# A change to a kernel

A Trainium2 kernel in Tile. Each change is traced through the code before it is run; then its result is given, and at the end why.

## The inputs

From the reference program:

~~~python
D_MODEL = 1024
BATCH = 1
SEQ = 1024
DEPTH = 1
MEM_LEN = 256
EPS = 1e-6
GLA_HEADS = 4
GLA_DK = 64
GLA_DV = 128
GLA_RANK = 16
GLA_TAU = 16.0
GLA_CHUNK = 64
SWA_HEADS = 8
SWA_KV_HEADS = 2
SWA_DH = 64
WINDOW = 128
REL_BUCKETS = 32
REL_MAX_DIST = 128
CROSS_HEADS = 4
CROSS_DH = D_MODEL // CROSS_HEADS
D_FF = 2816
CONV_WIDTH = 3
GLA_KW = GLA_HEADS * GLA_DK
GLA_VW = GLA_HEADS * GLA_DV
SWA_QW = SWA_HEADS * SWA_DH
SWA_KVW = SWA_KV_HEADS * SWA_DH
D_MIX = GLA_VW + SWA_QW
IN_SPLITS = (GLA_KW, GLA_KW, GLA_VW, GLA_VW, GLA_RANK, SWA_QW, SWA_KVW, SWA_KVW)
D_IN = 2320
kernel_name = "hybrid_gla_swa_parallel_heads"
_drawn_inputs = setup_inputs
def setup_inputs(seed: int = 0) -> dict:
    key = jax.random.key(seed)
    ks = jax.random.split(key, 24)
    f32 = jnp.float32
    def nrm(k, shape, scale):
        return jax.random.normal(k, shape, f32) * scale
    def gain(k, shape):
        return 1.0 + 0.02 * jax.random.normal(k, shape, f32)
    return {
        "x": nrm(ks[0], (BATCH, SEQ, D_MODEL), 1.0),
        "mem": nrm(ks[1], (BATCH, MEM_LEN, D_MODEL), 1.0),
        "norm_mix": gain(ks[2], (DEPTH, D_MODEL)),
        "w_in": nrm(ks[3], (DEPTH, D_MODEL, D_IN), D_MODEL ** -0.5),
        "w_alpha": nrm(ks[4], (DEPTH, GLA_RANK, GLA_KW), GLA_RANK ** -0.5),
        "b_alpha": nrm(ks[5], (DEPTH, GLA_KW), 0.1),
        "gla_gain": gain(ks[6], (DEPTH, GLA_DV)),
        "rel_bias": nrm(ks[7], (REL_BUCKETS, SWA_HEADS), 0.5),
        "sinks": nrm(ks[8], (DEPTH, SWA_HEADS), 0.5),
        "w_out": nrm(ks[9], (DEPTH, D_MIX, D_MODEL), D_MIX ** -0.5),
        "norm_cross": gain(ks[10], (DEPTH, D_MODEL)),
        "norm_mem": gain(ks[11], (DEPTH, D_MODEL)),
        "w_q_c": nrm(ks[12], (DEPTH, D_MODEL, D_MODEL), D_MODEL ** -0.5),
        "w_k_c": nrm(ks[13], (DEPTH, D_MODEL, D_MODEL), D_MODEL ** -0.5),
        "w_v_c": nrm(ks[14], (DEPTH, D_MODEL, D_MODEL), D_MODEL ** -0.5),
        "w_o_c": nrm(ks[15], (DEPTH, D_MODEL, D_MODEL), D_MODEL ** -0.5),
        "norm_ffn": gain(ks[16], (DEPTH, D_MODEL)),
        "w_up": nrm(ks[17], (DEPTH, D_MODEL, 2 * D_FF), D_MODEL ** -0.5),
        "conv_w": nrm(ks[18], (DEPTH, CONV_WIDTH, 2 * D_FF), CONV_WIDTH ** -0.5),
        "conv_b": nrm(ks[19], (DEPTH, 2 * D_FF), 0.01),
        "w_down": nrm(ks[20], (DEPTH, D_FF, D_MODEL), D_FF ** -0.5),
        "norm_final": gain(ks[21], (D_MODEL,)),
    }
def setup_inputs(seed=0):
    import zlib
    import numpy as np
    out = dict(_drawn_inputs(seed))
    spreads = {}
    factors = {'norm_mix': 3.032,
     'b_alpha': 2.792,
     'gla_gain': 6.208,
     'sinks': 28.939,
     'norm_cross': 8.0,
     'norm_mem': 8.0,
     'norm_ffn': 12.017,
     'conv_b': 24.029,
     'norm_final': 7.523}
    for name, (base, spread) in spreads.items():
        noise = np.random.default_rng([zlib.crc32(name.encode()), seed]).standard_normal(out[name].shape)
        drawn = base * np.exp(spread * noise) if base else spread * noise
        out[name] = __import__('jax').numpy.asarray(drawn.astype(out[name].dtype))
    for name, factor in factors.items():
        out[name] = (out[name] * factor).astype(out[name].dtype)
    return out
~~~

## The kernel

This version passes the check below. Parts that the changes do not touch are left out, as marked.

~~~python
import itertools
import math
from contextlib import ExitStack, contextmanager
import numpy as np
import concourse.bass as bass
import concourse.tile as tile
from concourse import mybir
from concourse.masks import make_identity
F32 = mybir.dt.float32
F32R = mybir.dt.float32r
BF16 = mybir.dt.bfloat16
I32 = mybir.dt.int32
AF = mybir.ActivationFunctionType
ALU = mybir.AluOpType
PSUM = bass.MemoryType.PSUM
DRAM = bass.MemoryType.DRAM
P = 128
T = 1024
D = 1024
NT = T // P
NK = D // P
MEM = 256
# ... lines 23 to 26 left out
NREL = 383
NW = 6
NPLAIN = 2
AHEAD = 2
# ... lines 31 to 44 left out
class Layer:
# ... lines 46 to 62 left out
    def stage(self, shape=(P, NK, P)):
        return self.wnew("st", shape, F32, 3)
# ... lines 65 to 73 left out
    def bank(self, role):
        return self.psum.tile([P, 512], F32, name=self.name("ps" + role), tag=role, bufs=self.roles[role])
    def split(self, src, hi, lo, gain=None):
        nc = self.nc
        if gain is None:
            h = nc.scalar.copy(out=hi, in_=src)
            l = nc.vector.tensor_tensor(out=lo, in0=src, in1=hi.bitcast(F32), op=ALU.subtract)
        else:
            h = nc.scalar.mul(out=hi, in_=src, mul=gain)
            l = nc.vector.scalar_tensor_tensor(out=lo, in0=src, scalar=gain, in1=hi.bitcast(F32),
                                               op0=ALU.mult, op1=ALU.subtract)
        return h, l
    def load(self, pieces, shape=(P, NK, P), alloc=None, parts=1, gains=None):
        st = self.fetch(pieces, shape)
        if gains is not None:
            self.nc.vector.tensor_tensor(out=st, in0=st, in1=gains.unsqueeze(2).to_broadcast(list(shape)),
                                         op=ALU.mult)
# ... lines 91 to 93 left out
        for c in range(0, shape[1], n):
            self.split(st[:, c:c + n], hi[:, c:c + n], lo[:, c:c + n])
        return hi, lo
    def fetch(self, pieces, shape=(P, NK, P)):
        st = self.stage(shape)
        for dst, src in pieces:
            self.fetched = self.nc.sync.dma_start(out=dst(st), in_=src)
        return st
    @staticmethod
    def columns(w, c0):
        return [(lambda t: t, w.rearrange("(kt p) c -> p kt c", p=P)[:, :, c0:c0 + P])]
    def load_cols(self, w, c0, gains=None):
        return self.load(self.columns(w, c0), gains=gains)
    def mm3(self, out, lh, ll, rh, rl, start, stop):
        mm = self.nc.tensor.matmul
        mm(out, lhsT=lh, rhs=rh, start=start, stop=False)
        mm(out, lhsT=lh, rhs=rl, start=False, stop=False)
        mm(out, lhsT=ll, rhs=rh, start=False, stop=stop)
    def proj_t(self, w, act, evac, order=range(NK), role="F"):
        hi, lo = w
        order = list(order)
        for h in range(2):
# ... lines 116 to 119 left out
            evac(slice(512 * h, 512 * h + 512), ps)
# ... lines 121 to 127 left out
    def rsqrt_steps(self, dst, ssq, n, width):
# ... lines 129 to 132 left out
        def guess():
            nc.vector.tensor_scalar(out=v, in0=ssq, scalar1=1.0 / n, scalar2=EPS, op0=ALU.mult, op1=ALU.add)
            nc.scalar.activation(out=t, in_=v, func=AF.Ln)
            nc.scalar.activation(out=y, in_=t, func=AF.Exp, scale=-0.5)
        def newton():
            nc.vector.tensor_tensor(out=t, in0=y, in1=y, op=ALU.mult)
            nc.vector.tensor_tensor(out=t, in0=t, in1=v, op=ALU.mult)
            nc.vector.tensor_scalar(out=t, in0=t, scalar1=-0.5, scalar2=1.5, op0=ALU.mult, op1=ALU.add)
            nc.vector.tensor_tensor(out=dst, in0=y, in1=t, op=ALU.mult)
        return guess, newton
    def sumsq(self, src, acc, n):
        junk = self.const.tile([P, T], BF16, name=self.name("junk"), tag="junk", bufs=1)
        self.nc.scalar.activation(out=junk[:, :n], in_=src, func=AF.Square, accum_out=acc)
    def broadcast_rows(self, cols, bc, halves=(0, 1), role="O"):
        nc = self.nc
        for h in halves:
            ps = self.bank(role)
            for i in range(4):
                nc.tensor.matmul(ps[:, i * P:(i + 1) * P], rhs=self.ident, start=True, stop=True,
                                 lhsT=cols[:, 4 * h + i:4 * h + i + 1].to_broadcast([P, P]))
            nc.scalar.copy(out=bc[:, 512 * h:512 * h + 512], in_=ps)
    def rstd_half(self, r, sq, half):
        ps = self.bank("O")
        for i in range(4 * half, 4 * half + 4):
            self.nc.tensor.matmul(ps[:, i:i + 1], lhsT=sq[:, i * P:(i + 1) * P], rhs=self.ones[:, 0:1],
                                  start=True, stop=True)
        sl = slice(4 * half, 4 * half + 4)
# ... lines 160 to 169 left out
    def act_set(self, s, after):
        with self.tc.issue_after(after.ins):
            self.nc.scalar.preload_act_table_set(s)
    def constants(self):
# ... lines 174 to 179 left out
        rows = [("norm_mix", a["norm_mix"], 8), ("norm_mem", a["norm_mem"], 8), ("norm_cross", a["norm_cross"], 8),
                ("norm_ffn", a["norm_ffn"], 8), ("gla_gain", a["gla_gain"], 1), ("conv_b", a["conv_b"], 44),
# ... lines 182 to 185 left out
        self.vec_at = 0
    def vectors(self, group, new, queue):
        nc, base = self.nc, self.vec_at
        v = new("vrows", [P, P], bufs=2)
        at = 0
        for nm, src, n in group:
            queue.dma_start(out=v[at:at + n, :], in_=src.rearrange("o (n p) -> (o n) p", p=P))
            self.col[nm] = base + at
            at += n
        ps = self.bank("O")
        nc.tensor.transpose(ps[:, :at], v[:at, :], self.ident[:at, :at])
        nc.vector.tensor_copy(out=self.vec[:, base:base + at], in_=ps[:, :at])
# ... lines 198 to 209 stand in the diff
        return self.vec[:, c:c + n]
    def v(self, nm, i=0):
        c = self.col[nm] + i
        return self.vec[:, c:c + 1]
    def swa_bias(self, new):
        nc, a = self.nc, self.a
        oh = new("prob", [BUCKETS + 1, NREL], bufs=4)
        nc.sync.dma_start(out=oh, in_=a["onehot"])
        rel = self.small("rel", [BUCKETS + 1, 8], bufs=1)
        nc.vector.memset(rel[BUCKETS:BUCKETS + 1], NEG)
        nc.sync.dma_start(out=rel[:BUCKETS], in_=a["rel_bias"])
        ps = self.bank("O")
# ... lines 222 to 227 left out
        for g in range(2):
            hs = slice(4 * g, 4 * g + 4)
            nc.sync.dma_start(out=skew[hs].rearrange("h (q i) -> h q i", i=NREL),
                              in_=line[hs].unsqueeze(1).to_broadcast([4, P, NREL]))
        src = skew[:, 127:127 + P * (NREL - 1)].rearrange("h (q i) -> q h i", i=NREL - 1)
        self.bias = [new("bias", [P, 4, 256], bufs=2) for _ in range(2)]
        for g in range(2):
            nc.sync.dma_start(out=self.bias[g], in_=src[:, 4 * g:4 * g + 4, 0:256])
# ... lines 236 to 245 left out
        nc.vector.tensor_scalar(out=self.nsink, in0=self.sink, scalar1=-1.0, scalar2=None, op0=ALU.mult)
# ... lines 247 to 263 left out
        parts = [[new("wg", [P, 3, MEM], F32R, 8) for _ in range(2)] for _ in range(3)]
# ... lines 265 to 275 left out
    def memory_parts(self, new):
# ... lines 277 to 281 left out
        weights, banks, keys = {}, [], []
        def room():
            return new("la", [P, 2, 512], F32R, 2)
        def save(t, src, ds, part):
            def high():
                nc.scalar.copy(out=t[:, 0], in_=src)
            def low():
                nc.vector.tensor_tensor(out=t[:, 1], in0=src, in1=t[:, 0].bitcast(F32), op=ALU.subtract)
                for q, d in enumerate(ds):
                    dst = d.rearrange("p (s x m) -> p s x m", s=2, x=2)[:, :, part]
                    nc.gpsimd.dma_start(out=dst, in_=t[:, :, q * MEM:(q + 1) * MEM].bitcast(F32))
            return high, low
        def prepare(n):
            if n < 8:
                c, k = 2 * (n // 4), 2 * (n % 4)
                shape, pieces = (P, 2, 512), [(lambda t: t, wv[:, k:k + 2, 256 * c:256 * c + 512])]
            else:
                shape, pieces = (P, NK, P), self.columns(a["w_k_c"][0], (n - 8) * P)
            st = self.fetch(pieces, shape)
            def high():
                weights[n] = self.wslot("wh", shape), self.wslot("wl", shape)
                nc.scalar.copy(out=weights[n][0], in_=st)
            def low():
                nc.vector.tensor_tensor(out=weights[n][1], in0=st, in1=weights[n][0].bitcast(F32), op=ALU.subtract)
            return high, low
        def multiply(n):
            wh, wl = weights.pop(n)
            if n < 8:
                c, k = 2 * (n // 4), 2 * (n % 4)
                if k == 0:
                    banks[:] = [self.bank("O") for _ in range(2)]
                for i in range(2):
                    tk = slice(i * P, (i + 1) * P)
                    for q in range(2):
                        self.mm3(banks[i], mh[k + q][:, tk], ml[k + q][:, tk], wh[:, q], wl[:, q], k + q == 0,
                                 k + q == NK - 1)
                if k < NK - 2:
                    return []
                (h0, l0), (h1, l1) = (save(room(), banks[i], (v_d[c], v_d[c + 1]), i) for i in range(2))
# ... lines 321 to 334 left out
    def load_row(self, i, keep, new):
        t = keep("gr", (P, T), bufs=4) if i < 4 else new("prob", (P, T), bufs=4)
        self.nc.sync.dma_start(out=t, in_=self.a["x"][0, i * P:(i + 1) * P, :])
        return t
    def save_x(self, new):
        self.xt_d = self.dram.tile([NK, P, T], F32, name="xt_d")
        for k, (hi, lo) in enumerate(self.x):
            for h in range(2):
                sl = slice(512 * h, 512 * h + 512)
# ... lines 344 to 346 left out
    def row_weights(self, cols, ks=range(NK), alloc=None):
# ... lines 348 to 351 left out
        for g in range(ks.start, ks.stop, step):
            m = min(step, ks.stop - g)
            pieces, at = [], 0
            for c0, c in cols:
                pieces.append((lambda t, at=at, c=c: t[:, :, at:at + c], w[:, g:g + m, c0:c0 + c]))
                at += c
# ... lines 358 to 361 left out
    def row_tile(self, i, weights, evac, role="F"):
        n, hs, ls = weights
        ps = self.bank(role)
        tk = slice(i * P, (i + 1) * P)
        for k, (xh, xl) in enumerate(self.x):
            self.mm3(ps[:, :n], xh[:, tk], xl[:, tk], hs[k], ls[k], k == 0, k == NK - 1)
        evac(i, ps)
    def rows_a(self, keep, new):
        nc = self.nc
        self.ga = keep("ga", [P, NT, 16])
        self.sv = new("sv", [P, NT, P])
        self.gva = keep("gva", [P, NT, P])
        def evac(i, ps):
            r = self.rstd[:, i:i + 1]
            nc.scalar.mul(out=self.ga[:, i], in_=ps[:, 0:16], mul=r)
            for d, c in ((self.sv, 16), (self.gva, 144)):
                nc.vector.tensor_scalar(out=d[:, i], in0=ps[:, c:c + P], scalar1=r, scalar2=None, op0=ALU.mult)
# ... lines 379 to 381 left out
        def load_weights(k0, k1):
            st, at = self.stage((P, k1 - k0, n)), 0
            for c0, c in cols:
                nc.sync.dma_start(out=st[:, :, at:at + c], in_=w[:, k0:k1, c0:c0 + c])
                at += c
            return st
        hs, ls = [None] * NK, [None] * NK
        def split_weights(st, k0, k1):
            hi, lo = (self.wslot("w", (P, k1 - k0, n)) for _ in range(2))
            for k in range(k0, k1):
                hs[k], ls[k] = hi[:, k - k0], lo[:, k - k0]
                self.split(st[:, k - k0], hs[k], ls[k], self.v("norm_mix", k))
        xr = [self.load_row(0, keep, new)]
        st = [load_weights(0, 3), load_weights(3, 6)]
        xr.append(self.load_row(1, keep, new))
        st.append(load_weights(6, 8))
        xr += [self.load_row(i, keep, new) for i in range(2, NT)]
# ... lines 399 to 404 left out
        def transposed(i, k):
            tk = slice(i * P, (i + 1) * P)
            ps = self.bank("S").rearrange("p (k t) -> p k t", k=4)
            for q in range(4):
                nc.tensor.transpose(ps[:, q], xr[i][:, (k + q) * P:(k + q + 1) * P], self.ident)
            self.split(ps, xh[:, k:k + 4, tk], xl[:, k:k + 4, tk])
# ... lines 411 to 414 left out
        def products(ps, i, ks):
            tk = slice(i * P, (i + 1) * P)
            for k in ks:
                self.mm3(ps[:, :n], xh[:, k, tk], xl[:, k, tk], hs[k], ls[k], k == 0, k == NK - 1)
        e = mybir.EngineType
        with self.tc.manual_schedule(engines={e.PE, e.DVE, e.Activation}):
            transposed(0, 0)
            split_weights(st[0], 0, 3)
            transposed(0, 4)
            for i in range(NT):
                ps = self.bank("FO"[i % 2])
                cuts = (0, 3, 6, NK) if i == 0 else (0, NK)
                for k0, k1 in zip(cuts, cuts[1:]):
                    if i == 0 and k0:
                        split_weights(st[k0 // 3], k0, k1)
# ... lines 430 to 440 left out
    def rows_b(self, new, weights, between):
        n, hs, ls = weights
        self.gvb = [new("gvb", [P, 2, 384], bufs=4) for _ in range(NT // 2)]
        def part(ps, i, ks):
            tk = slice(i * P, (i + 1) * P)
# ... lines 446 to 462 left out
    def gla_v(self, i, h):
        return self.gva[:, i] if h == 0 else self.gvb[i // 2][:, i % 2, P * (h - 1):P * h]
    def gate_silu(self, after):
        with self.tc.issue_after(after.ins):
            for t in self.gr:
                last = self.nc.scalar.activation(out=t, in_=t, func=AF.Silu)
        self.act_set(EXP_LN, last)
    def cols_in(self, t, w, scale):
        for _ in self.cols_parts(t, w, scale):
            pass
        return t
    def cols_parts(self, t, w, scale):
        hi, lo = w
        for h in range(2):
            sl = slice(512 * h, 512 * h + 512)
            ps = self.bank("F")
# ... lines 479 to 481 left out
            self.nc.vector.scalar_tensor_tensor(out=t[:, sl], in0=ps, scalar=scale, in1=self.rstd_bc[:, sl],
                                                op0=ALU.mult, op1=ALU.mult)
            yield
    def cols_gla(self, keep):
        w = self.a["w_in"][0]
        self.gk, self.gq, self.gr = [], [], []
        first = [self.load_cols(w, 256, self.mix_gains(0, NK))]
        def parts():
            for tiles, tag, c0, n, scale in ((self.gk, "gk", 256, 2, 1.0), (self.gq, "gq", 0, 2, 0.125),
                                             (self.gr, "gr", 1024, 4, 1.0)):
                for t in range(n):
                    dst = keep(tag, bufs=n)
                    tiles.append(dst)
                    weights = first.pop(0) if first else None
                    if weights is None and tiles is self.gk:
                        with self.tc.issue_after(self.masked.ins):
                            weights = self.load_cols(w, c0 + P * t, self.mix_gains(0, NK))
                    elif weights is None:
                        weights = self.load_cols(w, c0 + P * t, self.mix_gains(0, NK))
                    yield from self.cols_parts(dst, weights, scale)
# ... lines 502 to 511 left out
    def gla_gates(self, keep, new):
# ... lines 513 to 520 left out
        nc.vector.tensor_tensor(out=wal[64:96], in0=wf[64:96], in1=wal[64:96].bitcast(F32), op=ALU.subtract)
# ... lines 522 to 526 left out
        nc.vector.tensor_tensor(out=gs[:, :, 32:48], in0=self.ga, in1=gs[:, :, 0:16].bitcast(F32), op=ALU.subtract)
        at = new("prob", [96, T], F32R, 4)
        halves = [slice(0, 512), slice(512, 1024)]
        for h in range(2):
            ps = self.bank("S")
            for i in range(4):
                nc.tensor.transpose(ps[:96, i * P:(i + 1) * P], gs[:, 4 * h + i].bitcast(F32), self.ident)
            nc.vector.tensor_copy(out=at[:, halves[h]], in_=ps[:96])
        self.la = [keep("gr", bufs=4) for _ in range(2)]
        self.b = [keep("gr", bufs=4) for _ in range(2)]
# ... lines 537 to 539 left out
        for t in range(2):
            e = new("prob", [P, T], bufs=4)
            for sl in halves:
                ps = self.bank("S")
                nc.tensor.matmul(ps, lhsT=wal[:, t * P:(t + 1) * P], rhs=at[:, sl], start=True, stop=True)
# ... lines 545 to 547 left out
                nc.vector.scalar_tensor_tensor(out=self.la[t][:, sl], in0=ps, scalar=0.0, in1=e[:, sl], op0=ALU.min,
                                               op1=ALU.subtract)
            nc.vector.tensor_tensor_scan(out=self.b[t], data0=run, data1=self.la[t], initial=0.0, op0=ALU.mult,
# ... lines 551 to 554 left out
    def gla_decay_keys(self, keep):
        nc = self.nc
        self.ke = keep("ke", [P, 4, 2, 256])
        for t in range(2):
            b, d = self.chunks(self.b[t]), self.la[t]
            nc.vector.tensor_tensor(out=self.chunks(d), in0=b[:, :, 63:64].to_broadcast([P, 16, 64]), in1=b,
                                    op=ALU.subtract)
            nc.scalar.activation(out=d, in_=d, func=AF.Exp, scale=1.0 / 16)
            nc.vector.tensor_tensor(out=d, in0=d, in1=self.gk[t], op=ALU.mult)
            en = self.ke[:, 2 * t:2 * t + 2].rearrange("p g i c -> p (g i c)")
            nc.scalar.activation(out=en, in_=self.b[t], func=AF.Exp, scale=-1.0 / 16)
            nc.vector.tensor_tensor(out=self.gk[t], in0=self.gk[t], in1=en, op=ALU.mult)
# ... lines 567 to 574 left out
    def gla_decay_queries(self, keep):
        nc = self.nc
        self.dec = keep("dec", [P, 2, 16])
        for t in range(2):
# ... lines 579 to 581 left out
            nc.vector.tensor_tensor(out=self.gq[t], in0=self.gq[t], in1=eb, op=ALU.mult)
    def swa_fill(self, keep):
        columns = self.cols_gla(keep)
        def parts():
            for n in range(16):
                if n == 4:
                    self.gla_decay_keys(keep)
                elif n in (6, 7):
                    for g in (2 * n - 12, 2 * n - 11):
                        self.gla_key_rows(g)
                elif n == 8:
                    self.gla_decay_queries(keep)
                next(columns)
                yield
        return parts()
    def gla(self, new, prepare, multiply):
        nc = self.nc
        mixes = self.swa_mix()
        high, low, out = {}, {}, {}
        def weights(*parts):
            for n in parts:
                high[n], low[n] = prepare(n)
                if 6 <= n < 14:
                    with self.tc.issue_after(self.fetched.ins):
                        next(mixes)
        def splits(*parts):
            weights(*parts)
            for n in parts:
                high[n]()
                low[n]()
        def parts(*which):
            for n in which:
                out[n] = multiply(n)
        def read(n):
            for f in out[n]:
# ... lines 617 to 623 stand in the diff
        with self.tc.manual_schedule(engines={mybir.EngineType.DVE, mybir.EngineType.Activation}):
            splits(0, 1, 2)
            sums, pa = self.gla_state_sums(0), self.gla_attention(0)
            states = self.gla_states(0, state, sums, new)
            self.gla_mask(pa)
            parts(0, 1)
            splits(3, 4)
            po = self.gla_products(0, states)
            sums, pa = self.gla_state_sums(2), self.gla_attention(2)
            parts(2, 3)
            r, newton = self.gla_norm(po, new)
            states = self.gla_states(2, states[4], sums, new, newton)
            o = self.gla_scaled(po, r, new)
            self.gla_mask(pa)
            splits(5)
            gated = self.gla_gated(0, o, new)
            po = self.gla_products(2, states)
            sums, pa = self.gla_state_sums(4), self.gla_attention(4)
            read(3)
            self.gla_split(0, gated)
            parts(4, 5)
            weights(6)
            r, newton = self.gla_norm(po, new, high[6])
            states = self.gla_states(4, states[4], sums, new, newton)
            o = self.gla_scaled(po, r, new)
            low[6]()
            self.gla_mask(pa)
            splits(7)
            gated = self.gla_gated(2, o, new)
            parts(6, 7)
            self.gla_split(2, gated)
            splits(8, 9)
            po = self.gla_products(4, states)
            sums, pa = self.gla_state_sums(6), self.gla_attention(6)
            read(7)
            parts(8, 9)
            weights(10)
            r, newton = self.gla_norm(po, new, high[10])
            states = self.gla_states(6, states[4], sums, new, newton)
            o = self.gla_scaled(po, r, new)
            low[10]()
            self.gla_mask(pa)
            read(8)
            read(9)
            splits(11)
            gated = self.gla_gated(4, o, new)
            parts(10, 11)
            splits(12)
            parts(12)
            read(10)
            self.gla_split(4, gated)
            splits(13)
            read(11)
            po = self.gla_products(6, states)
            splits(14)
            parts(13, 14)
            weights(15)
            read(12)
            r, newton = self.gla_norm(po, new, high[15])
            low[15]()
            newton()
            read(13)
            o = self.gla_scaled(po, r, new)
            parts(15)
            read(14)
            read(15)
            gated = self.gla_gated(6, o, new)
            self.gla_split(6, gated)
        for u in range(2):
# ... lines 693 to 696 left out
    def gla_state_sums(self, i):
        ps = [self.bank("S").rearrange("p (q t v) -> p q t v", q=2, t=2) for _ in range(2)]
        for q in range(2):
            for t in range(2):
                for c, p in ((0, 0), (1, 1), (0, 1), (1, 0)):
                    h = 2 * t + p
                    self.nc.tensor.matmul(ps[c][64 * p:64 * p + 64, q, t],
                                          lhsT=self.ke[64 * c:64 * c + 64, i // 2, q, 64 * h:64 * h + 64],
                                          rhs=self.gla_v(i + q, h)[64 * c:64 * c + 64], start=True, stop=True)
        return ps
    def gla_states(self, i, state, ps, new, between=None):
        nc = self.nc
        states = [state]
        for n in range(4):
            if n == 2 and between:
                between()
            nxt = new("S", [P, 2, P], bufs=5)
            for t in range(2):
                nc.vector.scalar_tensor_tensor(out=nxt[:, t], in0=state[:, t],
                                               scalar=self.dec[:, t, 2 * i + n:2 * i + n + 1],
                                               in1=ps[n % 2][:, n // 2, t], op0=ALU.mult, op1=ALU.add)
            state = nxt
            states.append(nxt)
# ... lines 720 to 736 stand in the diff
        mm = self.nc.tensor.matmul
# ... lines 738 to 753 stand in the diff
        nc = self.nc
        ssq = self.small("gssq", [P, 8])
        for p in range(2):
            sq = new("lse", [P, 512], bufs=2).rearrange("p (n v) -> p n v", n=4)
            nc.scalar.activation(out=sq, in_=po[p], func=AF.Square)
            nc.vector.tensor_reduce(out=ssq[:, 4 * p:4 * p + 4], in_=sq, axis=mybir.AxisListType.X, op=ALU.add)
        if after:
            after()
        r = self.small("grs", [P, 8])
        guess, newton = self.rsqrt_steps(r, ssq, P, 8)
        guess()
        return r, newton
    def gla_scaled(self, po, r, new):
        o = [new("o", [P, 4, P], bufs=2) for _ in range(2)]
        for n in range(4):
            for p in range(2):
                self.scaled = self.nc.scalar.mul(out=o[p][:, n], in_=po[p][:, n], mul=r[:, 4 * p + n:4 * p + n + 1])
        return o
    def gla_gated(self, i, o, new):
        nc = self.nc
        tk = slice(i * P, (i + 2) * P)
        gated = []
        for u in range(2):
            pt = self.bank("S").rearrange("p (t q) -> p t q", t=2)
            for t in range(2):
# ... lines 779 to 787 stand in the diff
        sl = slice((i % 4) * P, (i % 4 + 2) * P)
        for u in range(2):
            hi, lo = self.og[u][i // 4]
            self.split(gated[u], hi[:, :, sl], lo[:, :, sl])
    def swa(self, new, fill):
        nc = self.nc
        self.ow_d = self.dram.tile([2, 2, 2, P, T], F32, name="ow_d")
        with self.tc.manual_schedule(engines={mybir.EngineType.PE}):
            probs, last = self.swa_softmax(0, new)
            for b in range(NT):
                done = probs
                if b < NT - 1:
                    probs, last = self.swa_softmax(b + 1, new)
                next(fill)
                pts = self.swa_transposed(b, done, new)
                next(fill)
                self.swa_values(b, pts, new)
        return last
# ... lines 806 to 809 left out
    def swa_softmax(self, b, new):
        nc = self.nc
        q = slice(b * P, (b + 1) * P)
        k0, nk = self.swa_keys(b)
        off = 256 - nk
        ps = [[self.bank("S").rearrange("p (t k) -> p t k", t=2) for _ in range(2)] for _ in range(2)]
        for u in range(2):
            for t in range(2):
                for g in range(2):
                    pr = slice(64 * g, 64 * g + 64)
                    nc.tensor.matmul(ps[u][g][:, t, :nk], lhsT=self.sq[2 * u + t][pr, q], rhs=self.sk[pr, k0:k0 + nk],
                                     start=True, stop=True)
        probs = []
        for u in range(2):
# ... lines 824 to 834 left out
            us = slice(4 * u, 4 * u + 4)
            nc.vector.scalar_tensor_tensor(out=nm, in0=mx, scalar=-1.0, in1=self.nsink[:, us], op0=ALU.mult,
                                           op1=ALU.min)
            den = self.small("den", [P, 4])
            for n in range(4):
                last = nc.scalar.activation(out=prob[:, n, :nk], in_=prob[:, n, :nk], func=AF.Exp,
# ... lines 841 to 843 left out
            last = nc.scalar.activation(out=es, in_=es, func=AF.Exp)
            nc.vector.tensor_tensor(out=den, in0=den, in1=es, op=ALU.add)
            nc.vector.reciprocal(out=den, in_=den)
            for n in range(4):
                nc.vector.tensor_scalar(out=prob[:, n, :nk], in0=prob[:, n, :nk], scalar1=den[:, n:n + 1],
                                        scalar2=None, op0=ALU.mult)
            probs.append(prob)
        return probs, last
    def swa_transposed(self, b, probs, new):
        nc = self.nc
        out = []
        for j in range(self.swa_keys(b)[1] // P):
            for g in range(2):
                pp = self.bank("S").rearrange("p (n q) -> p n q", n=4)
# ... lines 858 to 864 left out
    def swa_values(self, b, pts, new):
# ... lines 866 to 868 left out
        po = self.bank("O")
        for j in range(nb):
            for g in range(2):
                nc.tensor.matmul(po[64 * g:64 * g + 64], lhsT=self.sv[:, k0 // P + j, 64 * g:64 * g + 64],
                                 rhs=pts[2 * j + g], start=j == 0, stop=j == nb - 1)
        ow = [new("pts", [P, 512], F32R, 9) for _ in range(2)]
        self.split(po, *ow)
        for s, t in enumerate(ow):
            for u in range(2):
                dst = self.ow_d[s, u, b // 4].rearrange("p (t q) -> p t q", t=2)[:, :, (b % 4) * P:(b % 4 + 1) * P]
                src = t[:, 256 * u:256 * u + 256].bitcast(F32).rearrange("p (t q) -> p t q", t=2)
                nc.gpsimd.dma_start(out=dst, in_=src)
# ... lines 881 to 889 left out
    def mix_out(self, new, hcnew, o8):
        nc, a = self.nc, self.a
        tt = nc.vector.tensor_tensor
        sub, add = ALU.subtract, ALU.add
        t0, t1 = slice(0, 512), slice(512, 1024)
# ... lines 895 to 898 left out
        parts = {}
        ss = self.bc_tile("ss")
        def block(n, q, src):
# ... lines 902 to 904 left out
            self.split(src, hi, lo)
            self.qa.setdefault(n, []).append((hi, lo))
        for j in range(NK):
            c = slice(j * P, (j + 1) * P)
# ... lines 909 to 1011 left out
        tiles = {n: [[new("sx", [P, 2, 512], F32R, 12) for _ in range(2)] for _ in range(2)] for n in ("s2", "s1", "s4")}
        for n, at, sl in (("s1", 4, slice(512, 1024)), ("s2", 0, slice(512, 1024)), ("s4", 4, slice(0, 512))):
# ... lines 1014 to 1020 left out
    def query_weights(self, h, new, b22=None):
# ... lines 1022 to 1028 left out
    def query_pair(self, weights, order, banks, tmp, o8, between=iter(())):
        nc, mm = self.nc, self.nc.tensor.matmul
# ... lines 1031 to 1037 left out
        ps, first = {}, order[1] == "4"
# ... lines 1039 to 1082 left out
    def scores(self, q, kt, g):
        ps = self.bank("S").rearrange("p (i k) -> p i k", i=2)
        for i in range(2):
            tk = slice((2 * g + i) * P, (2 * g + i + 1) * P)
# ... lines 1087 to 1089 left out
    def softmax(self, ps, g, cpnew):
# ... lines 1091 to 1094 left out
        pr = cpnew("cp", [P, 2, MEM], bufs=3)
# ... lines 1096 to 1103 left out
    def queries(self, new, tmp, cpnew, kvnew, o8):
        nc = self.nc
        q_d = self.dram.tile([2, 2, 2, P, T], F32, name="q_d")
        keep = lambda: kvnew("kt", [P, 2, 2, MEM], F32R)
        weights = self.query_weights(2, new, keep())
        sums = self.query_sums(new)
# ... lines 1110 to 1130 left out
    def cross(self, new, cpnew, o8, hcnew, q, q_d, probs, kt):
        nc, a = self.nc, self.a
        self.oc = []
        kts, vms, parts = {0: kt}, {}, {}
# ... lines 1135 to 1143 left out
        def transposed(h, g):
            if (h, g // 2) not in parts:
                parts[h, g // 2] = [new("pt", [P, 2, 512], F32R, 4) for _ in range(2)]
            pt = self.bank("TO"[g % 2]).rearrange("p (k q) -> p k q", k=2)
            pr = probs.pop((h, g))
# ... lines 1149 to 1198 left out
        first = self.out_first(plain, o8, lambda tag, shape, bufs: cpnew("cp", shape, bufs=3))
# ... lines 1200 to 1208 left out
        weights = self.out_weights(1, new)
# ... lines 1210 to 1213 left out
        for _ in early:
            pass
        for _ in middle():
# ... lines 1217 to 1247 left out
        for _ in range(2):
# ... lines 1249 to 1273 left out
    def out_pair(self, j, weights, h, tmp, role, order, between):
        nc = self.nc
        tt, mm = nc.vector.tensor_tensor, nc.tensor.matmul
# ... lines 1277 to 1280 left out
        at = dict(zip(order, (0, 1, 0, 2, 0, 2, 0) if j == 1 else (0, 1, 2, 0, 1, 2, 0)))
# ... lines 1282 to 1326 left out
    def cross_out(self, new, tmp, o8, weights, bc):
# ... lines 1328 to 1331 left out
        last = NK // 2 - 1
# ... lines 1333 to 1377 left out
        between = {0: lambda: self.rstd_half(rf, self.ss, 0), 1: lambda: next(g), 2: lambda: self.rstd_half(rf, self.ss, 1),
# ... lines 1379 to 1410 left out
        for to, t, of, u in ((x1, t1, x0, t1), (x0, t1, x0, t0), (x0, t0, x1, t1), (x1, t0, x0, t0)):
# ... lines 1412 to 1415 left out
        for n, half in which:
# ... lines 1417 to 1425 left out
    def up_plain(self, w, new, us=None):
# ... lines 1427 to 1440 left out
    def block_weights(self, w, cg, cv, wnew, halves, t14_first=False, by_dma=False):
        nc = self.nc
        tt = nc.vector.tensor_tensor
        src = w.rearrange("(kt p) c -> p kt c", p=P)
# ... lines 1445 to 1448 left out
        def parts(t, slot):
            hi, lo = slot(), slot()
            self.parted, _ = self.split(t, hi, lo)
            return [(hi[:, c:c + 4], lo[:, c:c + 4]) for c in range(0, t.shape[1], 4)]
# ... lines 1453 to 1536 left out
    def ffn_up(self, j, us, new):
# ... lines 1538 to 1540 left out
        last = nc.scalar.activation(out=yg, in_=yg, func=AF.Silu)
# ... lines 1542 to 1544 left out
    def down_loads(self, pre, hcnew):
# ... lines 1546 to 1551 left out
        def fetch(x, key, k, tile, count):
            x[key][k:k + count] = [tile[:, q] for q in range(count)]
            if x is a:
                src = self.g_d[n * key[1] + k:n * key[1] + k + count, :, 512 * key[0]:512 * key[0] + 512]
                src = src.rearrange("k p t -> p k t")
            else:
                src = self.a["w_down"][0, (n * key[0] + k) * P:(n * key[0] + k + count) * P,
# ... lines 1559 to 1573 left out
    def ffn_down(self, pre, hcnew):
        nc, n = self.nc, NJ // 2
        tt = nc.vector.tensor_tensor
        sub, add, mult = ALU.subtract, ALU.add, ALU.mult
# ... lines 1578 to 1586 left out
        def operand(src, new=None):
# ... lines 1588 to 1593 left out
        def product(ps, left, right, first, before=(), later=(), ops=(), tail=1, end=None):
            lows = {}
            def step(i, k, g, w):
                tk = slice(i * P, (i + 1) * P)
# ... lines 1598 to 1666 left out
        def finish(t, r, done, dc, todo, tc, queue=nc.gpsimd):
            def one():
# ... lines 1669 to 1710 left out
        def s1(k):
            mark = lows[max(k, AHEAD)]
# ... lines 1713 to 1727 left out
        before = [snapshot(x[i], c22[i], 4 + i, 1) for i in range(4)]
# ... lines 1729 to 1779 left out
    def run(self):
# ... lines 1781 to 1784 left out
        with xs:
            self.xnew = xs.enter_context(self.pool("xpool", "right"))
            with self.pool("keep") as keep:
                psums.enter_context(self.banks(F=2, S=4, O=2))
                self.constants()
                with self.pool("p1") as new:
# ... lines 1791 to 1800 left out
                    first = self.row_weights([(640, 384)], range(4))
# ... lines 1802 to 1819 left out
        with self.banks(F=3, S=3, T=1, O=1):
# ... lines 1821 to 1833 left out
            with self.pool("a", "right") as anew, self.pool("u", "right") as new, ExitStack() as wxs:
                with o8s:
                    with sqs:
# ... lines 1837 to 1839 left out
                        plain, first = self.plain_weights(1, hcnew), plain
# ... lines 1841 to 1890 left out
~~~

## The check

Each version is built for the chip and then run in the instruction-level simulator with its race detector on. The run must end, and the outputs must be finite and agree with the reference within bounds. A version can fail by a data race, a semaphore race, a deadlock, NaN or inf, wrong values, a read of memory that it has not written, or a refusal by the build. The simulator fills memory that was never written with NaN and refuses most reads of bytes that still belong to an earlier tile. Tile gives a tile its slot at its first write; tiles of one tag take their slots in the order in which the code first writes them, while other ready work may be reordered; a deadlock over slots is found when the kernel is built. The race detector takes semaphore waits and drains, with what follows from them, as order. Queue order serves between TensorE's matmuls and transposes, except in the row-tile case below; on another engine it does not order a compute instruction's write after an earlier compute instruction's read, whatever the distance. It also counts as data races, when nothing orders them, two engines on one PSUM bank and 32-partition quadrant, reads included; two matmuls from different row tiles of one tiling mode into one bank and quadrant; and two Pool instructions in which different Q7 cores both read or both write the same 16 partitions, the cores being counted from each operand's start partition. A wait on an engine's compute instruction covers its earlier compute instructions. Most reads of SBUF or PSUM bytes last written under another tensor's name are refused, padding included.

## Change 1, to the kernel above

~~~diff
--- before.py
+++ after.py
@@ -198,12 +198,13 @@
         self.vec_at += at
     def masks(self, keep):
         nc = self.nc
-        m = keep("mask", [P, P], F32)
-        self.mask_att = keep("mask_att", [P, P], I32)
+        m = keep("mask", [P, 64], F32)
+        self.mask_att = keep("mask_att", [P, 64], I32)
         nc.gpsimd.memset(m, 1.0)
-        nc.gpsimd.memset(m[0:64, 64:128], 0.0)
-        nc.gpsimd.affine_select(out=m, in_=m, pattern=[[1, P]], compare_op=ALU.is_ge, fill=0.0, base=0,
-                                channel_multiplier=-1)
+        for c in range(2):
+            half = m[64 * c:64 * c + 64]
+            nc.gpsimd.affine_select(out=half, in_=half, pattern=[[1, 64]], compare_op=ALU.is_ge, fill=0.0, base=0,
+                                    channel_multiplier=-1)
         nc.vector.tensor_copy(out=self.mask_att, in_=m)
     def mix_gains(self, k, n):
         c = self.col["norm_mix"] + k
@@ -617,7 +618,7 @@
                 f()
         self.og = [[tuple(self.xnew("x", [P, 2, 512], F32R, 16) for _ in range(2)) for _ in range(2)]
                    for _ in range(2)]
-        self.att2 = new("att", [P, 2, 4, P])
+        self.att2 = new("att", [P, 2, 4, 64])
         nc.gpsimd.memset(self.att2, 0.0)
         state = new("S", [P, 2, P], bufs=5)
         nc.gpsimd.memset(state, 0.0)
@@ -720,17 +721,17 @@
         return states
     def gla_attention(self, i):
         nc = self.nc
-        pa = [self.bank("S").rearrange("p (n i) -> p n i", n=4) for _ in range(2)]
+        pa = [self.bank("S")[:, :256].rearrange("p (n i) -> p n i", n=4) for _ in range(2)]
         for q in range(2):
-            tk = slice((i + q) * P, (i + q + 1) * P)
-            for h in range(4):
-                t, p = h // 2, h % 2
-                pr = slice(64 * p, 64 * p + 64)
-                nc.tensor.matmul(pa[p][:, 2 * q + t], lhsT=self.gk[t][pr, tk], rhs=self.gq[t][pr, tk],
-                                 start=True, stop=True)
+            for t in range(2):
+                for c, p in ((0, 0), (1, 1), (0, 1), (1, 0)):
+                    pr = slice(64 * p, 64 * p + 64)
+                    c0 = (i + q) * P + 64 * c
+                    nc.tensor.matmul(pa[p][64 * c:64 * c + 64, 2 * q + t], lhsT=self.gk[t][pr, c0:c0 + 64],
+                                     rhs=self.gq[t][pr, c0:c0 + 64], start=True, stop=True)
         return pa
     def gla_mask(self, pa):
-        mask = self.mask_att.unsqueeze(1).to_broadcast([P, 4, P])
+        mask = self.mask_att.unsqueeze(1).to_broadcast([P, 4, 64])
         for p in range(2):
             self.nc.vector.copy_predicated(out=self.att2[:, p], mask=mask, data=pa[p])
     def gla_products(self, i, states):
@@ -738,16 +739,16 @@
         po = [self.bank("F").rearrange("p (n v) -> p n v", n=4) for _ in range(2)]
         for q in range(2):
             for t in range(2):
-                for p in range(2):
-                    first = q == t == 0
-                    mm(po[p][:, 2 * q + t], lhsT=self.att2[:, p, 2 * q + t], rhs=self.gla_v(i + q, 2 * t + p),
-                       start=first, stop=False, skip_group_check=not first)
+                for c, p in ((0, 0), (1, 1), (0, 1), (1, 0)):
+                    first, d, pr = q == t == 0, c ^ p, slice(64 * c, 64 * c + 64)
+                    mm(po[p][64 * d:64 * d + 64, 2 * q + t], lhsT=self.att2[pr, p, 2 * q + t],
+                       rhs=self.gla_v(i + q, 2 * t + p)[pr], start=first, stop=False, skip_group_check=not first)
         for q in range(2):
             for t in range(2):
                 for c, p in ((0, 0), (1, 1), (0, 1), (1, 0)):
                     pr = slice(64 * p, 64 * p + 64)
-                    c0 = (i + q) * P + 64 * c
-                    mm(po[p][64 * c:64 * c + 64, 2 * q + t], lhsT=self.gq[t][pr, c0:c0 + 64],
+                    c0, d = (i + q) * P + 64 * c, c ^ p
+                    mm(po[p][64 * d:64 * d + 64, 2 * q + t], lhsT=self.gq[t][pr, c0:c0 + 64],
                        rhs=states[2 * q + c][pr, t], start=False, stop=True, skip_group_check=q + t > 0)
         return po
     def gla_norm(self, po, new, after=None):
@@ -779,9 +780,14 @@
                 for q in range(2):
                     self.turned = nc.tensor.transpose(pt[:, t, q * P:(q + 1) * P], o[t][:, 2 * q + u], self.ident)
             g = new("eb", [P, 2, 2 * P], bufs=2)
-            for t in range(2):
-                nc.vector.scalar_tensor_tensor(out=g[:, t], in0=pt[:, t], scalar=self.v("gla_gain"),
-                                               in1=self.gr[2 * u + t][:, tk], op0=ALU.mult, op1=ALU.mult)
+            def gate(out, src, gr):
+                nc.vector.scalar_tensor_tensor(out=out, in0=src, scalar=self.v("gla_gain"), in1=gr, op0=ALU.mult,
+                                               op1=ALU.mult)
+            gate(g[:, 0], pt[:, 0], self.gr[2 * u][:, tk])
+            turned = [x.rearrange("p (q c i) -> p c q i", q=2, c=2)
+                      for x in (g[:, 1], pt[:, 1], self.gr[2 * u + 1][:, tk])]
+            for c in range(2):
+                gate(turned[0][:, c], turned[1][:, 1 - c], turned[2][:, c])
             gated.append(g)
         return gated
     def gla_split(self, i, gated):
~~~

### Trace

1. The diff, hunk by hunk.
- `masks`: `m` and `mask_att` shrink from [128, 128] to [128, 64]; the second memset goes; `affine_select` runs twice on Pool, on partitions 0:64 and 64:128.
- `gla`: `att2` (tag "att") shrinks to [128, 2, 4, 64].
- `gla_attention`: `pa[p]` uses columns 0:256 of an "S" bank; 16 matmuls with K=64, M=64, N=64, output partitions 64c.
- `gla_mask`: the mask broadcasts to [128, 4, 64].
- `gla_products`: both loops write the "F" banks `po[p]` at partitions 64d, d = c ^ p; the first loop now contracts over rows 64c:64c+64.
- `gla_gated`: the gate for t = 1 reads `pt` with the two chunk halves swapped.

2. `masks`, values. Does the second half get the right triangle? `base=0, channel_multiplier=-1, pattern=[[1, 64]]` keeps 1.0 where column minus channel is at least 0. Partition 64 + j is key j of chunk 1 and must keep columns i >= j. That holds if the channel counts from the operand's start partition. If it counts from partition 0, i - (64 + j) is always negative and the half is all zero. The Trainium skill does not say which; its page "DVE: scalar operands, raw-bit mode, write accounting and state across instructions" counts channels from the start partition, but for VectorE state only. This stays an open risk of wrong values.

3. `masks`, Pool ordering. The Pool sequence is `memset(m, 1.0)`, select on `m[0:64]`, select on `m[64:128]`. With cores counted from the start partition, the second select puts cores 0 to 3 on partitions 64:128, which cores 4 to 7 wrote in the memset. That is a read after write on the tile `m`, which Tile tracks and orders with a semaphore. The two selects touch disjoint partitions, so no 16-partition group is common to them. The removed memset carried only a dependency on the first memset. `tensor_copy(out=self.mask_att, in_=m)` reads 128 × 64 values, all written.

4. `gla_attention`, i = 0. For q = 0, t = 0 the four matmuls are: (c0,p0) rows 0:64 into `pa[0][0:64, 0]`; (c1,p1) rows 64:128 into `pa[1][64:128, 0]`; (c0,p1) rows 64:128 into `pa[1][0:64, 0]`; (c1,p0) rows 0:64 into `pa[0][64:128, 0]`. Does a bank see two row tiles? `pr = slice(64 * p, 64 * p + 64)` ties the row tile to p, and the bank is `pa[p]`, so each bank has one row tile. Each matmul has `start=True, stop=True` and nothing accumulates, so cleared bits do no harm. Last trip, i = 6, q = 1, c = 1: c0 = 7·128 + 64 = 960, columns 960:1024, inside T. All 128 partitions × 256 columns get written before `copy_predicated` reads them.

5. `gla_mask`. `out=self.att2[:, p]`, mask and `data=pa[p]` are all [128, 4, 64]; one input is PSUM, the SBUF operands start at partition 0. Masked positions keep the zero from `nc.gpsimd.memset(self.att2, 0.0)`, which covers the smaller tile whole.

6. `gla_products`, first loop, row tiles. Row tile is c, from `pr = slice(64 * c, 64 * c + 64)` on both `att2` and `gla_v`; output half is d.
- (c0,p0): rows 0:64, `po[0][0:64]`.
- (c1,p1): rows 64:128, `po[1][0:64]`.
- (c0,p1): rows 0:64, `po[1][64:128]`.
- (c1,p0): rows 64:128, `po[0][64:128]`.
Within this loop each bank × half has one row tile, c = d ^ p, on every (q, t). Each bank receives both row tiles, in different quadrants, which the check's rule allows.

7. Second loop, row tiles. Here `pr = slice(64 * p, 64 * p + 64)`, so the row tile is p, with K=64, M=64, N=128, the same tiling mode as the first loop now has.
- `po[0][0:64]`: first loop row tile 0, second loop row tile 0.
- `po[1][0:64]` (c1,p1): 1, then 1.
- `po[1][64:128]` (c0,p1): first loop row tile 0, second loop row tile 1.
- `po[0][64:128]` (c1,p0): first loop row tile 1, second loop row tile 0.
So for d = 1 two row tiles of one mode write the same bank and quadrants 2 and 3. No choice of d avoids it: tiles match only where c = p, and the XOR merely gathers both mismatches in the upper half. Before the change the first loop used the full 128 rows, another tiling mode, so the rule did not apply.

8. Does anything order those pairs? The last first-loop matmul, q = 1, t = 1, (c1,p0), writes `po[0][64:128, 3]` from rows 64:128. Four instructions later, q = 0, t = 0, (c1,p0) of the second loop writes `po[0][64:128, 0]` from rows 0:64. The Trainium skill, page "PSUM — Partial Sum Buffer", says that different row tiles may not access one bank at once and that software must synchronise them; disjoint columns do not help. Tile gives two TensorE instructions queue order only, and the check does not accept queue order across row tiles. The second loop's inputs are `gq`, finished in `swa_fill`, and `states`, written on VectorE by `gla_states` before `gla_mask(pa)` in the manual schedule; none of those writers follows a first-loop matmul of the same call. Lines 737 and 738 show only `mm` and `po`, and no wait or drain stands between the loops. The pair is unordered at the first call, `gla_products(0, states)`, on every schedule.

9. Written bits. At q = t = 0 all four matmuls start, one per bank × half, clearing that bank on two quadrants. Later (q, t) use fresh columns 128·(2q + t), find bits clear and overwrite; the second loop adds. The two starts in one bank lie in different quadrants and do not disturb each other.

10. Values of the swap. `po[1]` holds chunk 1 on partitions 0:64 and chunk 0 on 64:128. `gla_norm` and `gla_scaled` work per partition, with `r[:, 4 * p + n]` taken from the same `po[p]`. After the transpose, `pt[:, 1]` columns (q, d, i) hold chunk 1 - d; `turned[1][:, 1 - c]` goes to `turned[0][:, c]` with gate `turned[2][:, c]`, which restores token order. Each operand is [128, 2, 64] with step 128, a legal pattern, and all of `g[:, 1]` gets written. The `states[2 * q + c]` index is still by chunk.

11. Space only shrinks: `att2` from 4096 to 2048 bytes per partition, the masks by half; bank counts are unchanged.

12. Weighing. The row-tile conflict of steps 7 and 8 follows from printed lines and arises on every schedule, during the run. The mask channel question of step 2 is only possible and would show later, as wrong values. A build refusal over the shared bank rests on builder behaviour not printed. The forecast is a data race on `po[0][64:128]` and `po[1][64:128]` in the first `gla_products`.

Verdict before the run: it fails with a data race (chance of passing: 20 in 100).

### Result

The version failed with a data race.

~~~text
PsumBankConflict: PSUM bank conflict (core 0): PE WRITE(psF480_2753) and the earlier PE WRITE(psF480_2753) both use PSUM bank 6, partitions 64-95, and nothing orders them: the earlier instruction is PE instruction #1414 and engine PE is only synchronized with PE instructions through #1375. PSUM collision: two Tensor Engine matmuls from different row tiles (stationary operands at SBUF partitions 0 and 64, tiling mode 64x64) write the same PSUM bank quadrant (partitions 64-127 and 64-127) without ordering. The PE array runs different row tiles of one tiling mode concurrently; on trn2 this is NRT error 1004 (PSUM_COLLISION) at 4 or more fp32 columns per matmul and silently wrong sums at 1-2 columns.
Prior Instruction I-2768 :  PE Matmult out=[dt.float32@psF480_2753_set+33152:[[512, 64], [1, 128]]] in=[dt.float32@gvb422_2372_set+640:[[768, 64], [1, 128]], dt.float32@att452_2640_set+448:[[512, 64], [1, 64]]] start_tensor_calc=False stop_tensor_calc=False tile_size=(64, 64) tile_position=(0, 64) 
Current Instruction I-2772 :  PE Matmult out=[dt.float32@psF480_2753_set+32768:[[512, 64], [1, 128]]] in=[dt.float32@S453_2642_set+16384:[[256, 64], [1, 128]], dt.float32@gq238_1449_set+65536:[[1024, 64], [1, 64]]] start_tensor_calc=False stop_tensor_calc=True tile_size=(64, 64) tile_position=(64, 64) 
~~~

## Trying a fix

Steps 7 and 8 found it: I-2768 is the first loop's last (c1,p0) matmul, row tile 64; I-2772 is the second loop's, row tile 0. Both write partitions 64-127 of bank 6. The repair must take the first loop out of the 64x64 mode by contracting over 128 rows.

~~~diff
--- before.py
+++ after.py
@@ -619,5 +619,5 @@
         self.og = [[tuple(self.xnew("x", [P, 2, 512], F32R, 16) for _ in range(2)) for _ in range(2)]
                    for _ in range(2)]
-        self.att2 = new("att", [P, 2, 4, 64])
+        self.att2 = new("att", [P, 2, 4, P])
         nc.gpsimd.memset(self.att2, 0.0)
         state = new("S", [P, 2, P], bufs=5)
@@ -732,7 +732,9 @@
         return pa
     def gla_mask(self, pa):
-        mask = self.mask_att.unsqueeze(1).to_broadcast([P, 4, 64])
         for p in range(2):
-            self.nc.vector.copy_predicated(out=self.att2[:, p], mask=mask, data=pa[p])
+            for c in range(2):
+                pr = slice(64 * c, 64 * c + 64)
+                mask = self.mask_att[pr].unsqueeze(1).to_broadcast([64, 4, 64])
+                self.nc.vector.copy_predicated(out=self.att2[pr, p, :, pr], mask=mask, data=pa[p][pr])
     def gla_products(self, i, states):
         mm = self.nc.tensor.matmul
@@ -740,14 +742,14 @@
         for q in range(2):
             for t in range(2):
-                for c, p in ((0, 0), (1, 1), (0, 1), (1, 0)):
-                    first, d, pr = q == t == 0, c ^ p, slice(64 * c, 64 * c + 64)
-                    mm(po[p][64 * d:64 * d + 64, 2 * q + t], lhsT=self.att2[pr, p, 2 * q + t],
-                       rhs=self.gla_v(i + q, 2 * t + p)[pr], start=first, stop=False, skip_group_check=not first)
+                for p in range(2):
+                    first = q == t == 0
+                    mm(po[p][:, 2 * q + t], lhsT=self.att2[:, p, 2 * q + t], rhs=self.gla_v(i + q, 2 * t + p),
+                       start=first, stop=False, skip_group_check=not first)
         for q in range(2):
             for t in range(2):
                 for c, p in ((0, 0), (1, 1), (0, 1), (1, 0)):
                     pr = slice(64 * p, 64 * p + 64)
-                    c0, d = (i + q) * P + 64 * c, c ^ p
-                    mm(po[p][64 * d:64 * d + 64, 2 * q + t], lhsT=self.gq[t][pr, c0:c0 + 64],
+                    c0 = (i + q) * P + 64 * c
+                    mm(po[p][64 * c:64 * c + 64, 2 * q + t], lhsT=self.gq[t][pr, c0:c0 + 64],
                        rhs=states[2 * q + c][pr, t], start=False, stop=True, skip_group_check=q + t > 0)
         return po
@@ -781,12 +783,7 @@
                     self.turned = nc.tensor.transpose(pt[:, t, q * P:(q + 1) * P], o[t][:, 2 * q + u], self.ident)
             g = new("eb", [P, 2, 2 * P], bufs=2)
-            def gate(out, src, gr):
-                nc.vector.scalar_tensor_tensor(out=out, in0=src, scalar=self.v("gla_gain"), in1=gr, op0=ALU.mult,
-                                               op1=ALU.mult)
-            gate(g[:, 0], pt[:, 0], self.gr[2 * u][:, tk])
-            turned = [x.rearrange("p (q c i) -> p c q i", q=2, c=2)
-                      for x in (g[:, 1], pt[:, 1], self.gr[2 * u + 1][:, tk])]
-            for c in range(2):
-                gate(turned[0][:, c], turned[1][:, 1 - c], turned[2][:, c])
+            for t in range(2):
+                nc.vector.scalar_tensor_tensor(out=g[:, t], in0=pt[:, t], scalar=self.v("gla_gain"),
+                                               in1=self.gr[2 * u + t][:, tk], op0=ALU.mult, op1=ALU.mult)
             gated.append(g)
         return gated
~~~

The first loop again uses 128 rows, as in the passing kernel, while scores stay 64 wide per chunk. Four masked copies fill the diagonal blocks of att2; the memset keeps the other blocks zero, so chunks do not mix. att2 returns to 4096 bytes per partition, which fitted before. Partition ranges of each copy agree. The main remaining risk is the channel origin of the second affine_select, which could give wrong values. Chance of passing: 87 in 100.

The patched version passed the check.

The run confirms that `gla_products` no longer races; the patched version was not run on a chip. The patch cures the fault but gives up the 64-row first loop, the smaller `att2`, the half swap and the two-copy `gla_mask`; it keeps narrow `masks` and 64-wide scores. "I-2768 is the first loop's last (c1,p0) matmul, row tile 64" is false: it is (c0,p1), row tile 0, and I-2772 has row tile 64. "must" overstates: a semaphore wait would also serve.

## Why change 1 failed

The rule, from the message and the Trainium skill's "PSUM — Partial Sum Buffer": row tiles of one tiling mode need synchronisation on a bank × quadrant, and queue order is not that. Before the change the first loop contracted over 128 rows, another mode, and the second gave `po[p]` row tile p only. On a chip (not run), overlap at 128 fp32 columns raises error 1004, by both sources.

The trace in hindsight. Steps 7 and 8 decided it: step 7 listed both mismatched bank halves, and step 8 found no wait between the loops. One detail of step 8 is false: it has all of `states` written on VectorE, but in the first call `states[0]`, which the second loop reads at q = c = 0, comes from `nc.gpsimd.memset(state, 0.0)`. That writer follows no first-loop matmul either, so the conclusion stands. Step 8 worked the twin pair on `po[0][64:128]`; the message reports the `po[1]` pair, met one matmul earlier.

The failing version was built and reached this matmul, which settles step 12's doubt about a build refusal. The patched version keeps the changed `masks` and passes, so the channel doubt of step 2 and the Pool ordering of step 3 are closed for the simulator.

To carry over. When a full-height matmul is cut into 64-row tiles, list the row tile of every matmul of that tiling mode for each PSUM bank × quadrant, across all loops that write there, whether or not they accumulate. Where two row tiles meet, look for a semaphore wait or a drain that orders them, directly or through other instructions, since queue order does not count.
